# A change to a kernel

A Trainium2 kernel in Tile. Each change is traced through the code before it is run; then its result is given, and at the end why.

## The inputs

From the reference program:

~~~python
D_MODEL = 1024
BATCH = 1
SEQ = 512
DEPTH = 1
CHUNK = 64
QBLOCK = 128
SB_HEADS = 8
SB_HEAD_DIM = 64
SB_WIDTH = SB_HEADS * SB_HEAD_DIM
HG_HEADS = 8
HG_KDIM = 64
HG_VDIM = 64
HG_WIDTH = HG_HEADS * HG_KDIM
HG_VWIDTH = HG_HEADS * HG_VDIM
N_BRANCHES = 2
N_GROUPS = 4
EXPERTS_PER_GROUP = 4
N_EXPERTS = N_GROUPS * EXPERTS_PER_GROUP
TOP_K_INNER = 2
D_EXPERT = 512
IN_COLS = 3 * SB_WIDTH + 2 * HG_WIDTH + 2 * HG_VWIDTH + N_BRANCHES * D_MODEL
EPS = 1e-6
MEM_LEN = 256
RET_HEADS = 8
RET_DK = 64
RET_DV = 64
RET_CHUNK = 128
RET_WIDTH = RET_HEADS * RET_DV
RET_THETA_BASE = 10000.0
DIFF_HEADS = 4
DIFF_DQK = 64
DIFF_DV = 2 * DIFF_DQK
DIFF_WIDTH = DIFF_HEADS * DIFF_DV
Q_BLOCK = 128
MIX_WIDTH = RET_WIDTH + DIFF_WIDTH
RET_QK_COLS = RET_HEADS * RET_DK
DIFF_QK_COLS = DIFF_HEADS * 2 * DIFF_DQK
IN_SIZES = (RET_QK_COLS, RET_QK_COLS, RET_WIDTH, RET_WIDTH, DIFF_QK_COLS, DIFF_QK_COLS, DIFF_WIDTH)
XATTN_HEADS = 4
XATTN_DH = D_MODEL // XATTN_HEADS
def setup_inputs(seed=0):
    out = dict(first_inputs(seed))
    for name, value in second_inputs(seed + 1).items():
        if name != "x":
            out[name + "_2"] = value
    return out
def setup_inputs(seed=0):
    import zlib
    import numpy as np
    out = dict(_drawn_inputs(seed))
    spreads = {}
    factors = {'hg_norm_g': 3.816,
     'b_router_group': 3.286,
     'b_router_expert': 4.951,
     'diff_q_gain_2': 5.593,
     'diff_k_gain_2': 4.491,
     'diff_subln_2': 6.119,
     'group_scale_2': 4.301,
     'norm_x_2': 8.0,
     'norm_mem_2': 8.0,
     'xq_gain_2': 8.0,
     'xk_gain_2': 8.0,
     'norm_ffn_2': 13.956}
    for name, (base, spread) in spreads.items():
        noise = np.random.default_rng([zlib.crc32(name.encode()), seed]).standard_normal(out[name].shape)
        drawn = base * np.exp(spread * noise) if base else spread * noise
        out[name] = __import__('jax').numpy.asarray(drawn.astype(out[name].dtype))
    for name, factor in factors.items():
        out[name] = (out[name] * factor).astype(out[name].dtype)
    return out
~~~

## The kernel

This version passes the check below. Parts that the changes do not touch are left out, as marked.

~~~python
import math
from contextlib import ExitStack
import numpy as np
import concourse.bass as bass
import concourse.tile as tile
from concourse import mybir
F32 = mybir.dt.float32
F32R = mybir.dt.float32r
BF = mybir.dt.bfloat16
U8 = mybir.dt.uint8
I32 = mybir.dt.int32
AF = mybir.ActivationFunctionType
OP = mybir.AluOpType
AX = mybir.AxisListType.X
# ... lines 15 to 17 left out
S = 512
NT = 4
# ... lines 20 to 29 left out
def shape_constants():
    p = np.arange(128)[:, None]
    f = np.arange(128)[None, :]
    c = {}
    f32 = np.float32
    c["ident"] = (p == f).astype(f32)
    c["ones64"] = (p // 64 == f // 64).astype(f32)
    c["tri"] = (p >= f).astype(f32)
    c["strict"] = (p < f).astype(f32)
    c["neg_sb"] = np.where(p >= f, f32(NEG), f32(0))
    c["neg_df"] = np.where(f > p, f32(NEG), f32(0))
    c["slot"] = np.broadcast_to(f, (128, 128)).astype(f32)
    blk = np.broadcast_to(np.arange(4)[None, :, None], (128, 4, 1))
    pos = np.broadcast_to(p[:, :, None], (128, 4, 1))
    c["tok"] = np.concatenate([pos, blk, np.ones_like(blk)], 2).reshape(128, 12).astype(f32)
    c["spare"] = (S + p).astype(f32)
    c["eid"] = np.broadcast_to(np.arange(16)[None, :], (128, 16)).astype(f32)
    names = ["ident", "ones64", "tri", "strict", "neg_sb", "neg_df", "slot", "tok", "eid", "spare"]
# ... lines 48 to 51 left out
    small = np.ascontiguousarray(np.concatenate([c[n] for n in names], 1), dtype=f32)
    t = np.arange(S)
    seg = np.broadcast_to((t % 128 != 0)[None, :], (128, S)).astype(f32)
    u = np.arange(S)[None, :] - p
    rel = np.where(u >= 0, u, 1e9).astype(f32)
    half = 32
    inv = (f32(1.0) / (f32(10000.0) ** np.linspace(0.0, 1.0, half, dtype=f32))).astype(f32)
    ang = (t.astype(f32)[:, None] * inv[None, :]).astype(f32)
    cos = np.cos(ang).astype(f32).T
    sin = np.sin(ang).astype(f32).T
    ct = np.concatenate([cos, cos, cos, cos], 0)
    st = np.concatenate([-sin, sin, -sin, sin], 0)
    big = np.ascontiguousarray(np.concatenate([seg, rel, ct, st], 1), dtype=f32)
    masks = []
    for m in (1, 2, 4, 8, 16):
        masks.append((p // (2 * m) == np.arange(64)[None, :] // m) & (p % (2 * m) < m))
    lev = np.ascontiguousarray(np.concatenate(masks, 1), dtype=f32)
    return {"c_small": small, "c_big": big, "c_mask": lev}, off
# ... lines 70 to 72 left out
def body(tc, a, out):
    nc = tc.nc
    V, A, T, G = nc.vector, nc.scalar, nc.tensor, nc.gpsimd
    es = ExitStack()
    def pool(name, bufs, side=None, space=None, stack=None):
# ... lines 78 to 86 left out
                          reason="order")
    cp = pool("cp", 1)
    sp = pool("sp", 2)
    wp = pool("wp", 1)
    hp = pool("hp", 1)
    ps = pool("ps", 1, space=PSUM)
    dp = pool("dp", 1, space=DRAM)
    banks = [ExitStack(), None]
# ... lines 95 to 101 stand in the diff
        return ps.tile([128, 512], F32, name=name, tag=tag, bufs=2)
    def psum2():
        return banks[1][0].tile([128, 2, 512], F32, name="ps2", tag="at2", bufs=banks[1][2])
    def new_hT():
        return (hp.tile([128, 8, S], F32R, name="hTh"), hp.tile([128, 8, S], F32R, name="hTl"))
    x_in = a["x"][0]
    st1 = ExitStack()
    jp = pool("j1", 2, side="right", stack=st1)
# ... lines 110 to 112 left out
    def gain_row(n):
        g = sp.tile([128, D], F32, name="gain", bufs=1)
        nc.scalar.dma_start(g, bcast_row(a[n], D))
        return g
    xin = [jp.tile([128, D], F32, name="xin", bufs=4) for _ in range(NT)]
    g1 = sp.tile([128, D], F32, name="gain", bufs=1)
# ... lines 119 to 122 left out
    for t in range(1, NT):
        nc.sync.dma_start(xin[t], x_in[t * 128:(t + 1) * 128, :])
        if t > 1:
            raw0.append(wp.tile([128, 8, 128], F32, name="wraw", tag="wraw", bufs=3))
# ... lines 127 to 132 left out
    epsc = cp.tile([128, 1], F32, name="epsc")
    V.memset(epsc, EPS)
    onec = cp.tile([128, 1], F32, name="onec")
# ... lines 136 to 139 left out
    ident = cp.tile([128, 128], F32, name="ident")
    V.tensor_copy(ident, cs("ident"))
    CE = 1024
    def split(src, nk, ncol, raw=None, after=None, new=None, tags=(("whi", 4), ("wlo", 4))):
# ... lines 144 to 146 left out
            w = new(nk, ncol) if new else wp.tile([128, nk, ncol], F32, name="wraw", tag="wraw", bufs=3)
            nc.sync.dma_start(w, src)
        hi, lo = (wp.tile([128, nk, ncol], F32R, name=t, tag=t, bufs=n) for t, n in tags)
        i1 = A.copy(hi, w)
# ... lines 151 to 157 left out
    def load(w2, k0, nk, c0, ncol, after=None, new=None):
# ... lines 159 to 162 left out
    def mm3(o, lh, ll, rh, rl, first, last):
        T.matmul(o, lh, rh, start=first, stop=False)
        T.matmul(o, lh, rl, start=False, stop=False)
        T.matmul(o, ll, rh, start=False, stop=last)
    def ws(w2, nk, c0, ntile, x, n, evac, lead=0, raws=()):
# ... lines 168 to 170 left out
        for j in range(ntile):
# ... lines 172 to 177 left out
            cc = slice((j % per) * 128, (j % per) * 128 + 128)
            if j < lead:
                if j == 0:
                    firsts = []
                o = psum("mm")
                firsts.append((o, wh, wl, cc))
                if j == lead - 1:
                    for hf in range(2):
                        t0, t1 = hf * n // 2, (hf + 1) * n // 2
                        for o, wh, wl, cc in firsts:
                            for k in range(nk):
                                mm3(o[:, t0:t1], wh[:, k, cc], wl[:, k, cc], xh[k][:, t0:t1], xl[k][:, t0:t1],
# ... lines 190 to 193 left out
            o = psum("mm")
            for k in range(nk):
                mm3(o[:, :n], wh[:, k, cc], wl[:, k, cc], xh[k][:, :n], xl[k][:, :n], k == 0, k == nk - 1)
            evac(j, o[:, :n])
    def ts(w2, nk, c0, ntok, x, evac, by_token=True, tag="mm", after=None, korder=None, new=None):
        xh, xl = parts(x)
        kk = CE // 512
        ks = korder or list(range(0, nk, kk))
        def part(o, w, k0, t):
            wh, wl = w
            for k in range(kk):
                mm3(o, xh[k0 + k][:, t * 128:(t + 1) * 128], xl[k0 + k][:, t * 128:(t + 1) * 128],
                    wh[:, k, :], wl[:, k, :], k0 == ks[0] and k == 0, k0 == ks[-1] and k == kk - 1)
        if by_token:
            ch = [load(w2, k0, kk, c0, 512, after, new) for k0 in ks]
            for t in range(ntok):
                o = psum(tag)
# ... lines 211 to 213 left out
        else:
            o = [psum(tag[t] if isinstance(tag, list) else tag) for t in range(ntok)]
            for k0 in ks:
                w = load(w2, k0, kk, c0, 512, after, new)
# ... lines 218 to 221 left out
    def hilo(hi, lo, src):
        A.copy(hi, src)
        last_lo[:] = [V.tensor_sub(lo, src, hi.bitcast(F32))]
    last_lo = []
    def normed(xrow, g, p, pre=None):
        ss = sp.tile([128, 1], F32, name="ss", bufs=4)
        lr = sp.tile([128, 1], F32, name="lnr", bufs=4)
        q = sp.tile([128, 1], F32, name="rstd", bufs=4)
        j = p.tile([128, D], F32, name="hn", bufs=2)
        if pre is None:
            A.activation(j, xrow, AF.Square, accum_out=ss)
        else:
            A.activation(j[:, 512:], xrow[:, 512:], AF.Square, accum_out=ss)
        A.activation(lr, ss, AF.Ln, bias=epsc if pre is None else pre, scale=1.0 / D)
        A.activation(q, lr, AF.Exp, scale=-0.5)
        h = p.tile([128, D], F32, name="hn", bufs=2)
        for c in (0, 512):
            V.scalar_tensor_tensor(h[:, c:c + 512], xrow[:, c:c + 512], q, g[:, c:c + 512], op0=OP.mult, op1=OP.mult)
        return h
    def half_ss(xrow, p):
        ss = sp.tile([128, 1], F32, name="ss", bufs=4)
        j = p.tile([128, 512], F32, name="hj", bufs=1)
        A.activation(j, xrow[:, :512], AF.Square, accum_out=ss)
        pre = sp.tile([128, 1], F32, name="pre", bufs=4)
        V.tensor_scalar(pre, ss, 1.0 / D, EPS, op0=OP.mult, op1=OP.add)
        return pre
    def transposed(h, t, put, tag="tp"):
        for c0 in (0, 4):
            o = psum(tag).rearrange("p (c t) -> p c t", c=4)
            for c in range(4):
                T.transpose(o[:, c, :], h[:, (c0 + c) * 128:(c0 + c + 1) * 128], ident)
# ... lines 253 to 257 left out
    def rms_bcast(m, n, p, w=S, rbufs=2, name="rb"):
        q = p.tile([128, S], F32, name=name, bufs=rbufs)[:, :w]
        A.activation(q, m, AF.Ln, bias=epsc, scale=1.0 / n)
        A.activation(q, q, AF.Exp, scale=-0.5)
        return q
    def sums(tag, ones, *sq):
        w = sq[0].shape[1]
        m = psum2()[:, 0, :w] if tag == "at2" else psum(tag)[:, :w]
        for i, q in enumerate(sq):
            T.matmul(m, ones, q, start=(i == 0), stop=(i == len(sq) - 1))
        return m
# ... lines 269 to 271 left out
    ones64r = cp.tile([128, 128], F32R, name="ones64r")
    order(V.tensor_copy(ones64r, cs("ones64")), last_lo[0])
    ones64 = ones64r.bitcast(F32)
    eid = cp.tile([128, 16], F32, name="eid")
    order(V.tensor_copy(eid, cs("eid")), last_lo[0])
    spare = cp.tile([128, 1], F32, name="spare")
    order(V.tensor_copy(spare, cs("spare")), last_lo[0])
    rows = ip.tile([128, 128], F32, name="rows")
    G.memset(rows, 0.0)
# ... lines 281 to 292 left out
        r += 1
    pr = psum("tp")
    T.transpose(pr[:, :128], rows, ident)
    cols = cp.tile([128, 128], F32, name="cols")
    order(V.tensor_copy(cols, pr[:, :128]), last_lo[0])
    def col(n, i=0):
        return cols[:, RO[n] + i:RO[n] + i + 1]
    identb = cp.tile([128, 128], BF, name="identb")
# ... lines 301 to 307 stand in the diff
    slotb = cp.tile([128, 128], BF, name="slotb")
    order(V.tensor_copy(slotb, cs("slot")), last_lo[0])
    tokb = cp.tile([128, NT, 3], BF, name="tokb")
    order(V.tensor_copy(tokb, cs("tok").rearrange("p (b c) -> p b c", c=3)), last_lo[0])
    onesb = cp.tile([128, 128], BF, name="onesb")
    G.memset(onesb, 1.0)
    tri = cp.tile([128, 128], F32R, name="tri")
    order(V.tensor_copy(tri, cs("tri")), last_lo[0])
    onesr = cp.tile([128, 128], F32R, name="onesr")
    order(V.tensor_copy(onesr, onesb), last_lo[0])
    onesf = onesr.bitcast(F32)
    lo_ = RO["hg_lb_logits"]
    l0, l1 = cols[:, lo_:lo_ + 4], cols[:, lo_ + 4:lo_ + 8]
    lbt = cp.tile([128, 5, 4], F32, name="lbt")
# ... lines 322 to 325 left out
    A.activation(lbt[:, 1:3, :], lbt[:, 1:3, :], AF.Exp)
    V.tensor_add(lmx, le0, le1)
    V.reciprocal(lmx, lmx)
    V.tensor_mul(lb, le0, lmx)
    V.tensor_scalar(oml, lb, -1.0, 1.0, op0=OP.mult, op1=OP.add)
# ... lines 331 to 335 left out
    ls = cp.tile([128, 2], F32, name="ls")
    V.reduce_sum(ls, lp, axis=AX)
    A.activation(ls, ls, AF.Exp)
    lam = cp.tile([128, 1], F32, name="lam")
    V.scalar_tensor_tensor(lam, ls[:, 0:1], 0.2, ls[:, 1:2], op0=OP.add, op1=OP.subtract)
    gdf = cp.tile([128, 4], F32, name="gdf")
    V.tensor_scalar(gdf, cols[:, RO["group_scale_2"] + 4:RO["group_scale_2"] + 8], col("diff_subln_2"), 1.0 - 0.2,
                    op0=OP.mult, op1=OP.mult)
    gq8 = cp.tile([128, 1], F32, name="gq8")
    V.tensor_scalar(gq8, col("diff_q_gain_2"), 0.125, None, op0=OP.mult)
    ini.close()
    st1.close()
    at = ExitStack()
    yp = pool("yp", 1, stack=at)
    yhg = [yp.tile([128, 4, S], F32R, name=f"yhg{i}") for i in range(2)]
    ysb = [yp.tile([128, 4, S], F32R, name=f"ysb{i}") for i in range(2)]
    slp = pool("slp", 1, stack=at)
    def slot(name):
        return slp.tile([128, S], F32, name=name, tag="sl", bufs=NSL)
    w_in = a["w_in"][0]
    hgst = ExitStack()
    hg = pool("hg", 1, side="right", stack=hgst)
    segf = hg.tile([128, S], F32, name="lf", bufs=1)
    nc.scalar.dma_start(segf, a["c_big"][:, 0:S])
    seg = hg.tile([128, S], BF, name="seg")
    V.tensor_copy(seg, segf)
    mk = hg.tile([128, 5, 8, 64], U8, name="mk")
    mf = hg.tile([128, S], F32, name="lf", bufs=1)[:, :320]
    nc.scalar.dma_start(mf, a["c_mask"])
    V.tensor_copy(mk, mf.rearrange("p (m f) -> p m f", f=64)[:, :, None, :].to_broadcast([128, 5, 8, 64]))
    hq, hk, hc, hv = {}, {}, {}, {}
    hgt = hg.tile([128, 4, S], F32, name="hgt")
    def ev_f(t, o):
        s = slot("hk")
        hk[t] = s
# ... lines 371 to 381 stand in the diff
        hv[t] = slot("hv")
        A.copy(hv[t], o)
    ws(w_in, 8, 2048, 4, hT, S, ev_f, lead=2, raws=raw0)
    ws(w_in, 8, 1536, 4, hT, S, ev_q)
    pre_le = ln_exp_tables()
    for t in range(4):
        lf = hg.tile([128, S], F32, name="lf", bufs=1)
        order(A.activation(lf, hk[t], AF.Ln), pre_le)
        hc[t] = slot("hc")
        V.tensor_tensor_scan(hc[t], seg, lf, 0.0, op0=OP.mult, op1=OP.add)
        V.tensor_scalar(hk[t], hk[t], -1.0, 1.0, op0=OP.mult, op1=OP.add)
    ts(w_in, 8, 2560, 4, hT, ev_i)
    ws(w_in, 8, 3072, 4, hT, S, ev_g)
# ... lines 395 to 403 stand in the diff
    def blocks(ap):
        return ap.rearrange("p (b t) -> p b t", b=4)
    turn = [0]
    def hgrn_pair(t):
# ... lines 408 to 419 stand in the diff
            K_, Q_ = KT[i], QT[i]
            ng = S // (2 * m)
            cv = halves(cum, m)
            e = hg.tile([128, S], F32, name="e", bufs=2)
            ev = halves(e, m)
            ref = cv[:, :, 0, m - 1:m].to_broadcast([128, ng, m])
            V.tensor_sub(ev[:, :, 1, :], cv[:, :, 1, :], ref)
            if m > 1:
                V.tensor_sub(ev[:, :, 0, :], ref, cv[:, :, 0, :])
                A.activation(e, e, AF.Exp)
                V.tensor_mul(halves(K_, m)[:, :, 0, :], halves(k, m)[:, :, 0, :], ev[:, :, 0, :])
# ... lines 431 to 453 stand in the diff
        e = hg.tile([128, S], F32, name="e", bufs=2)
        for b in range(3):
            cc = slice(b * 128, (b + 1) * 128)
            A.activation(e[:, cc], cum[:, cc], AF.Exp, scale=-1.0, bias=tot[b])
        V.tensor_mul(K_[:, 0:384], k[:, 0:384], e[:, 0:384])
        dec = hg.tile([128, 2, 1], F32, name="dec", bufs=2)
        A.activation(dec, blocks(cum)[:, 1:3, 127:128], AF.Exp)
# ... lines 461 to 475 stand in the diff
            for h in range(2):
                p_ = slice(64 * h, 64 * h + 64)
                if b == 0:
                    V.tensor_copy(st[p_, 0, p_], kv[p_, 0, p_])
                else:
                    V.scalar_tensor_tensor(st[p_, b, p_], st[p_, b - 1, p_], dec[p_, b - 1, :], kv[p_, b, p_],
                                           op0=OP.mult, op1=OP.add)
        o = psum("tp")
        for b in range(4):
            cc = slice(b * 128, (b + 1) * 128)
            if b:
                T.matmul(o[:, cc], st[:, b - 1, :], qd[:, (b - 1) * 128:b * 128], start=False, stop=False)
            for h in range(2):
                T.matmul(o[64 * h:64 * h + 64, cc], hv[b][:, (2 * t + h) * 64:(2 * t + h + 1) * 64], std[:, h, b, :],
# ... lines 490 to 496 stand in the diff
        hilo(yhg[0][:, t, :], yhg[1][:, t, :], y)
    for t in range(4):
        hgrn_pair(t)
    sq_, sk_, sv_ = {}, {}, {}
    def ev_sq(t0):
        def f(t, o):
            for h in range(2):
                q = slot("sq")
                sq_[2 * (t0 + t) + h] = q
                G.memset(q[64 - 64 * h:128 - 64 * h, :], 0.0)
                A.activation(q[64 * h:64 * h + 64, :], o[64 * h:64 * h + 64, :], AF.Copy, scale=0.125)
        return f
    def ev_sk(t0):
        def f(t, o):
            sk_[t0 + t] = slot("sk")
            last_sk[:] = [A.copy(sk_[t0 + t], o)]
        return f
    def ev_sv(t, o):
        sv_[t] = slot("sv")
        A.copy(sv_[t], o)
    last_sk = []
    ts(w_in, 8, 1024, 4, hT, ev_sv)
    for t in range(4):
        ws(w_in, 8, t * 128, 1, hT, S, ev_sq(t))
        ws(w_in, 8, 512 + t * 128, 1, hT, S, ev_sk(t))
    hgst.close()
# ... lines 523 to 528 stand in the diff
        t = h // 2
        z = sb.tile([128, 1280], F32, name="z", bufs=2)
        ph = sb.tile([128, 1280], F32R, name="ph", bufs=2)
        pl = sb.tile([128, 1280], F32R, name="pl", bufs=2)
        for j in range(4):
            n = S - 128 * j
            cc = slice(COL[j], COL[j + 1])
            o = psum("at")[:, :n]
            T.matmul(o, sk_[t][:, j * 128:(j + 1) * 128], sq_[h][:, j * 128:], start=True, stop=False)
            T.matmul(o[:, :128], identb, negsb, start=False, stop=True)
            V.tensor_copy(z[:, cc], o)
            e = sb.tile([128, S], F32, name="ea", bufs=3)[:, :n]
            A.activation(e, o, AF.Abs)
            A.activation(e, e, AF.Exp, scale=-1.0)
            A.activation(e, e, AF.Ln, bias=onec)
            V.scalar_tensor_tensor(e, z[:, cc], 0.0, e, op0=OP.max, op1=OP.add)
            hilo(ph[:, cc], pl[:, cc], e)
        y = psum("tp", name="ysbp")
        for j in range(4):
            n = S - 128 * j
            cc = slice(COL[j], COL[j + 1])
            o = psum("at")[:, :n]
            for i in range(j, 4):
                m = tri if i == j else onesr
                ci = slice(COL[i], COL[i + 1])
                oo = o[:, (i - j) * 128:]
                T.matmul(oo, m, ph[:, ci], start=(i == j), stop=False)
                T.matmul(oo, m, pl[:, ci], start=False, stop=(i == 3))
            w = sb.tile([128, S], F32, name="ea", bufs=3)[:, :n]
            V.tensor_sub(w, z[:, cc], o)
            last_exp[:] = [A.activation(w, w, AF.Exp)]
            T.matmul(y[64 * (h % 2):64 * (h % 2) + 64, 128 * j:], sv_[j][:, h * 64:(h + 1) * 64], w,
# ... lines 561 to 566 left out
    def ev_gate(key):
        def f(t, o):
            n = t + (8 if key == "h" else 0)
            gt[key, t] = slot("gt") if n not in GX else slp2.tile([128, S], F32, name="gt2", bufs=len(GX))
            order(A.copy(gt[key, t], o), last_sk[0])
# ... lines 572 to 609 left out
    at.close()
    def residual_product(w2, xT, p, then, tag="at", korder=None):
# ... lines 612 to 640 left out
            return wp.tile([128, nk, ncol], F32, name="wraw", tag="wraw", bufs=3)
# ... lines 642 to 648 left out
    G.memset(zz, 0.0)
# ... lines 650 to 658 left out
    def route_block(t, pre):
# ... lines 660 to 663 left out
        def put(c0, t_, o):
            A.copy(tT[:, c0:c0 + 4, :], o)
        transposed(h, t, put)
        pl_ = psum("at")
        for k in range(8):
            T.matmul(pl_[:20, :128], wr[:, k, :], tT[:, k, :], start=(k == 0), stop=(k == 7))
        lgT = rp.tile([20, 128], F32, name="lgT", bufs=2)
        V.tensor_scalar(lgT, pl_[:20, :128], br, None, op0=OP.add)
        pq = psum("at")
        T.transpose(pq[:, :20], lgT, ident[:20, :20])
# ... lines 674 to 679 left out
    def place(v):
        c = rt([NT, 4, 4])
        V.tensor_tensor(c, v[:, :, None, :].to_broadcast([128, NT, 4, 4]),
                        v[:, :, :, None].to_broadcast([128, NT, 4, 4]), op=OP.is_gt)
        for j in range(1, 4):
            V.tensor_tensor(c[:, :, j, :j], v[:, :, :j], v[:, :, j:j + 1].to_broadcast([128, NT, j]), op=OP.is_ge)
        r = rt([NT, 4])
        V.reduce_sum(r, c, axis=AX)
# ... lines 688 to 690 left out
    V.tensor_scalar(og, place(gl), 0.0, None, op0=OP.is_equal)
    em = rt([NT, 4, 4])
    V.tensor_mul(em, el.rearrange("p b (g j) -> p b g j", g=4), og[:, :, :, None].to_broadcast([128, NT, 4, 4]))
    ing = rt([NT, 4])
    V.reduce_sum(ing, em.rearrange("p b g j -> p b j g"), axis=AX)
    pl = place(ing)
    def of_group(q, o_):
        V.tensor_mul(q.rearrange("p b (g j) -> p b g j", g=4), og[:, :, :, None].to_broadcast([128, NT, 4, 4]),
                     o_[:, :, None, :].to_broadcast([128, NT, 4, 4]))
    both = rt([NT, 4])
    V.tensor_scalar(both, pl, 1.5, None, op0=OP.is_lt)
    oab = rk.tile([128, NT, 16], BF, name="oab")
    of_group(oab, both)
    pk = psum("at")
    for b in range(NT):
        for c in range(b):
            T.matmul(pk[:, b * 16:(b + 1) * 16], onesb, oab[:, c, :], start=(c == 0), stop=False)
        T.matmul(pk[:, b * 16:(b + 1) * 16], strictb, oab[:, b, :], start=(b == 0), stop=True)
    rank = pk[:, :64].rearrange("p (b e) -> p b e", b=NT)
    mrank = rt([NT, 16])
    V.scalar_tensor_tensor(mrank, rank, 1.0, oab, op0=OP.add, op1=OP.mult)
    V.tensor_scalar(mrank, mrank, -1.0, None, op0=OP.add)
    gm = rt([NT])
    V.reduce_max(gm, gl, axis=AX)
    gd = rt([NT, 4])
    V.tensor_sub(gd, gl, gm[:, :, None].to_broadcast([128, NT, 4]))
    A.activation(gd, gd, AF.Exp)
    wgrp = rt([NT])
    V.reduce_sum(wgrp, gd, axis=AX)
    oh, mm_ = [], []
    for i in range(2):
        o_ = rt([NT, 4])
        V.tensor_scalar(o_, pl, float(i), None, op0=OP.is_equal)
        oh.append(rt([NT, 16]))
# ... lines 725 to 728 left out
        V.reduce_sum(mm_[i], m_, axis=AX)
# ... lines 730 to 733 left out
    V.tensor_scalar(den, dd, 1.0, None, op0=OP.add)
# ... lines 735 to 777 left out
    V.tensor_scalar(nov, cnt, float(CAP), None, op0=OP.is_gt)
    for lim in range(2 * CAP, S, CAP):
        V.tensor_scalar(tmp, cnt, float(lim), None, op0=OP.is_gt)
        V.tensor_add(nov, nov, tmp)
    ovi = rt([16])
    V.tensor_tensor_scan(ovi, onesf[:, :16], nov, 0.0, op0=OP.mult, op1=OP.add)
# ... lines 784 to 790 left out
    def ev_k(t, o):
        A.copy(knT[:, t, :], o)
# ... lines 793 to 795 left out
        if t % 2:
            rb = rk.tile([128, 256], F32, name="krb", bufs=2)
            A.activation(rb, sums("tp", onesf, kraw[t - 1], q), AF.Ln, bias=epsc, scale=1.0 / 256)
            A.activation(rb, rb, AF.Exp, scale=-0.5)
            for i in range(2):
                kn = knT[:, t - 1 + i, :]
                V.scalar_tensor_tensor(kn, kn, col("xk_gain_2", i), rb, op0=OP.mult, op1=OP.mult)
    def ev_v(c0):
        def f(t, o):
            A.copy(mv[:, t, c0:c0 + 512], o)
# ... lines 806 to 811 left out
    def fetch(ix, i):
        G.indirect_dma_start(out=XG[:CAP, i, :], out_offset=None, in_=xn_d[:, :],
                             in_offset=bass.IndirectOffsetOnAxis(ap=ix, axis=0))
    def prep(j, i):
        xg = XG[:CAP, j, :]
        for c0 in (0, 4):
            o = psum("at")[:, :4 * CAP].rearrange("p (c t) -> p c t", c=4)
            for c in range(4):
                T.transpose(o[:, c, :], xg[:, (c0 + c) * 128:(c0 + c + 1) * 128], ident[:CAP, :CAP])
            hilo(XT[:, 2 * i, c0:c0 + 4, :], XT[:, 2 * i + 1, c0:c0 + 4, :], o)
    def expert(wsrc, ix, wcol, i, then=None):
# ... lines 823 to 826 left out
        for wn in ("w_exp_gate", "w_exp_up"):
            o = psum("mm")[:CAP, :]
# ... lines 829 to 832 left out
            gu.append(o)
# ... lines 834 to 838 left out
        last_silu[:] = [A.activation(act, gu[0], AF.Silu)]
# ... lines 840 to 842 left out
        def turn():
            o = psum("tp")[:, :4 * CAP].rearrange("p (c t) -> p c t", c=4)
            for c in range(4):
                T.transpose(o[:, c, :], act[:, c * 128:(c + 1) * 128], ident[:CAP, :CAP])
            hilo(ah, al, o)
        def down():
            oo = [psum("at")[:CAP, :] for _ in range(2)]
# ... lines 850 to 854 left out
            for c in range(2):
                A.activation(yo[:, c * 512:(c + 1) * 512], oo[c], AF.Copy, scale=wcol)
            G.indirect_dma_start(out=xa_d[:, :], out_offset=bass.IndirectOffsetOnAxis(ap=ix, axis=0),
# ... lines 858 to 887 left out
    def further_blocks():
        with tc.If(nb > 0):
            it = rk.tile([128, 1], F32, name="it")
            V.memset(it, 0.0)
            with tc.For_i(0, nb, 1):
                sel = rk.tile([128, 16], F32, name="sel")
                s2 = rk.tile([128, 16], F32, name="s2")
                V.tensor_scalar(sel, ovb, it, None, op0=OP.is_le)
                V.tensor_scalar(s2, ovi, it, None, op0=OP.is_gt)
                V.tensor_mul(sel, sel, s2)
                q3 = rk.tile([128, 3], F32, name="q3")
                V.tensor_mul(s2, sel, eid)
                V.reduce_sum(q3[:, 0:1], s2, axis=AX)
                V.tensor_mul(s2, sel, ovb)
                V.reduce_sum(q3[:, 1:2], s2, axis=AX)
                V.tensor_sub(q3[:, 1:2], it, q3[:, 1:2])
                V.tensor_scalar(q3[:, 1:2], q3[:, 1:2], float(CAP), float(CAP), op0=OP.mult, op1=OP.add)
                ms = rk.tile([128, NT, 16], F32, name="ms")
                V.tensor_mul(ms, mrank, sel[:, None, :].to_broadcast([128, NT, 16]))
                mb = rk.tile([128, NT], F32, name="mb")
                V.reduce_sum(mb, ms, axis=AX)
                V.tensor_scalar(mb, mb, q3[:, 1:2], None, op0=OP.subtract)
                two = rk.tile([128, NT, 6], F32, name="two")
                for c in range(6):
                    V.tensor_mul(ms, tw[:, :, :, c], sel[:, None, :].to_broadcast([128, NT, 16]))
                    V.reduce_sum(two[:, :, c], ms, axis=AX)
                twb = rk.tile([128, NT, 6], BF, name="twb")
                V.tensor_copy(twb, two)
                pi = psum("tp")[:CAP, :6]
                for b in range(NT):
                    eq = rk.tile([128, CAP], BF, name="eqs", bufs=8)
                    V.tensor_scalar(eq, slotb[:, :CAP], mb[:, b:b + 1], None, op0=OP.is_equal)
                    T.matmul(pi, eq, twb[:, b, :], start=(b == 0), stop=(b == NT - 1))
# ... lines 921 to 969 left out
        nc.gpsimd.dma_start(xv, xa_d[t * 128:(t + 1) * 128, :])
        x2 = normed(xv, gf, cb)
        nc.gpsimd.dma_start(x2_d[t * 128:(t + 1) * 128, :], x2)
        transposed(normed(x2, gn, cb), t, put_hT(hT))
    cst.close()
    est.close()
    mixp = ExitStack()
# ... lines 977 to 990 stand in the diff
        q = tmp_(name, 1)
        A.activation(q, o, AF.Square)
        hl = [tb.tile([128, S], F32R, name=name + n, bufs=2 if name == "sq" else 1) for n in "hl"]
        hilo(*hl, q)
        return sums(tag, ones, *hl)
    def qk_norm(o):
        raw = tmp_("raw", 4)
        V.tensor_copy(raw, o)
        return raw, rms_bcast(sq_sums("tp", ones64r, o, "sq"), 64, tb)
    def ev_dq(c):
        def f(t, o):
            raw, rb = qk_norm(o)
            dqn[c + t] = slot2("dq")
            V.scalar_tensor_tensor(dqn[c + t], raw, gq8, rb, op0=OP.mult, op1=OP.mult)
        return f
    def ev_dk(c):
        def f(t, o):
            raw, rb = qk_norm(o)
            dkn[c + t] = slot2("dk")
            V.scalar_tensor_tensor(dkn[c + t], raw, col("diff_k_gain_2"), rb, op0=OP.mult, op1=OP.mult)
        return f
    def ev_dv(t, o):
        dvn[t] = slot2("dv")
        A.copy(dvn[t], o)
    def diff_head(h):
# ... lines 1016 to 1044 stand in the diff
            mx[i][4 + h] = mp.tile([128, S], F32R, name="mxd", tag="mxd", bufs=8)
        hilo(mx[0][4 + h], mx[1][4 + h], y)
    ts(w2, 8, 3072, 4, hT, ev_dv)
    for c in (0, 2):
        ws(w2, 8, 2048 + c * 128, 2, hT, S, ev_dq(c))
        ws(w2, 8, 2560 + c * 128, 2, hT, S, ev_dk(c))
        for h in (c, c + 1):
            diff_head(h)
    tabs = tb.tile([128, 3, S], F32, name="tabs")
    nc.scalar.dma_start(tabs, a["c_big"][:, S:4 * S].rearrange("p (i t) -> p i t", i=3))
    rel, ct, st_ = tabs[:, 0, :], tabs[:, 1, :], tabs[:, 2, :]
    rv, rq, rk_ = {}, {}, {}
    rg = {}
    def ev_rv(t, o):
        rv[t] = slot2("rv")
        A.copy(rv[t], o)
    def ev_rg(t, o):
        rg[t] = slot2("rg")
        A.copy(rg[t], o)
    def rotated(o, scale):
        raw = tmp_("raw", 4)
        A.activation(raw, o, AF.Copy, scale=scale)
        sw = tmp_("sw", 2)
# ... lines 1068 to 1073 left out
    def ev_rq(c):
        def f(t, o):
            raw, sw = rotated(o, 1.0)
            rq[c + t] = slot2("rq")
            V.tensor_add(rq[c + t], raw, sw)
        return f
    def ev_rk(c):
        def f(t, o):
            raw, sw = rotated(o, 0.125)
            rk_[c + t] = slot2("rk")
            V.tensor_add(rk_[c + t], raw, sw)
        return f
# ... lines 1086 to 1105 stand in the diff
        for i in range(2):
            mx[i][t] = slot2("mxr", F32R)
        hilo(mx[0][t], mx[1][t], y)
    ts(w2, 8, 1024, 4, hT, ev_rv)
    for c in (0, 2):
        ws(w2, 8, c * 128, 2, hT, S, ev_rq(c))
        ws(w2, 8, 512 + c * 128, 2, hT, S, ev_rk(c))
        if c == 0:
            ws(w2, 8, 1536, 4, hT, S, ev_rg)
            for t in range(4):
                A.activation(rg[t], rg[t], AF.Silu)
            ln_exp_tables()
# ... lines 1118 to 1124 stand in the diff
    for t in range(NT):
        nc.gpsimd.dma_start(xr[:, t, :], x2_d[t * 128:(t + 1) * 128, :])
    def normed_product(w, xT, gname, korder=None):
        g = gain_row(gname)
        st = ExitStack()
        p = pool("nx", 1, side="right", stack=st)
        hT_ = new_hT()
        def then(t, pre):
            transposed(normed(xr[:, t, :], g, p, pre), t, put_hT(hT_))
        residual_product(w, xT, p, then, ["mm", "mm", "tp", "tp"], korder)
        st.close()
# ... lines 1136 to 1140 left out
    oT = (xa.tile([128, 8, S], F32R, name="xoh"), xa.tile([128, 8, S], F32R, name="xol"))
    qn = {}
    vh, vl = (xa.tile([128, 2, D], F32R, name=n) for n in ("vh", "vl"))
    def xtile(name, bufs, dt=F32):
        return xa.tile([128, S], dt, name=name, bufs=bufs)
    def ev_xq(t, o):
# ... lines 1147 to 1150 left out
        sh, sl = xtile("xsh", 2, F32R), xtile("xsl", 2, F32R)
        hilo(sh, sl, q)
        qn[t] = (raw, sh, sl)
        if t % 2:
            rb = rms_bcast(sums("tp", onesr, *qn[t - 1][1:], sh, sl), 256, xa, rbufs=1)
            for i in range(2):
                raw = qn[t - 1 + i][0]
                V.scalar_tensor_tensor(raw, raw, col("xq_gain_2", i), rb, op0=OP.mult, op1=OP.mult)
            x_head(t // 2)
    def x_head(h):
        pts = [psum("at") for _ in range(2)]
        for i2 in range(2):
            o = psum("at").rearrange("p (i m) -> p i m", i=2)
            for i in range(2):
                bb = slice((2 * i2 + i) * 128, (2 * i2 + i + 1) * 128)
                for c in range(2):
                    T.matmul(o[:, i, :], qn[2 * h + c][0][:, bb], knT[:, 2 * h + c, :], start=(c == 0), stop=(c == 1))
            mx_ = sp.tile([128, 2], F32, name="xmx", bufs=3)
            V.reduce_max(mx_, o, axis=AX)
            V.tensor_scalar(mx_, mx_, -1.0 / 16, None, op0=OP.mult)
            sm = sp.tile([128, 2], F32, name="xsm", bufs=3)
            p = xa.tile([128, 2, 256], F32, name="xp_", bufs=2)
            for i in range(2):
                A.activation(p[:, i, :], o[:, i, :], AF.Exp, bias=mx_[:, i:i + 1], scale=1.0 / 16,
                             accum_out=sm[:, i:i + 1])
            V.reciprocal(sm, sm)
            for i in range(2):
                b = 2 * i2 + i
                V.tensor_scalar(p[:, i, :], p[:, i, :], sm[:, i:i + 1], None, op0=OP.mult)
                for mb in range(2):
                    T.transpose(pts[mb][:, b * 128:(b + 1) * 128], p[:, i, mb * 128:(mb + 1) * 128], ident)
# ... lines 1182 to 1184 left out
        for mb in range(2):
            pT.append((xtile("xph", 2, F32R), xtile("xpl", 2, F32R)))
            hilo(*pT[-1], pts[mb])
        for c in range(2):
            o = psum("tp" if h < 3 else "at")
            cc = slice(h * 256 + c * 128, h * 256 + (c + 1) * 128)
            for mb in range(2):
                mm3(o, vh[:, mb, cc], vl[:, mb, cc], *pT[mb], mb == 0, mb == 1)
            hilo(oT[0][:, 2 * h + c, :], oT[1][:, 2 * h + c, :], o)
    ws(a["xq_2"][0], 8, 0, 8, hT, S, ev_xq, lead=2)
    hT = normed_product(a["xo_2"][0], oT, "norm_ffn_2")
# ... lines 1196 to 1201 left out
    def ev_fg(t, o):
        sg[t] = fp.tile([128, S], F32, name="fsg", bufs=1)
        A.activation(sg[t], o, AF.Silu)
# ... lines 1205 to 1221 left out
    ts(a["w_down_2"][0], NH, 0, 4, aT, ev_out(0), by_token=False, tag="at")
# ... lines 1223 to 1229 left out
def build(inputs):
# ... lines 1231 to 1233 left out
    for name, arr in list(inputs.items()) + list(CONSTS.items()):
        arr = np.ascontiguousarray(arr)
# ... lines 1236 to 1247 left out
~~~

## The check

Each version is built for the chip and then run in the instruction-level simulator with its race detector on. The run must end, and the outputs must be finite and agree with the reference within bounds. A version can fail by a data race, a semaphore race, a deadlock, NaN or inf, wrong values, a read of memory that it has not written, or a refusal by the build. The simulator fills memory that was never written with NaN and refuses most reads of bytes that still belong to an earlier tile. Tile gives a tile its slot at its first write; tiles of one tag take their slots in the order in which the code first writes them, while other ready work may be reordered; a deadlock over slots is found when the kernel is built.

## Change 1, to the kernel above

~~~diff
--- before.py
+++ after.py
@@ -95,7 +95,7 @@
     def four_banks(name, pairs=0):
         banks[0].close()
         banks[1] = (pool(name, 1, space=PSUM, stack=banks[0]), 4 - 2 * pairs, pairs)
-    four_banks("at0")
+    four_banks("at0", 2)
     def psum(tag, name="ps"):
         if tag == "at":
             return banks[1][0].tile([128, 512], F32, name=name, tag="at", bufs=banks[1][1])
@@ -301,7 +301,7 @@
     order(V.tensor_copy(identb, ident), last_lo[0])
     negsb = cp.tile([128, 128], BF, name="negsb")
     order(V.tensor_copy(negsb, cs("neg_sb")), last_lo[0])
-    negdf = cp.tile([128, 128], F32, name="negdf")
+    negdf = cp.tile([128, 128], BF, name="negdf")
     order(V.tensor_copy(negdf, cs("neg_df")), last_lo[0])
     strictb = cp.tile([128, 128], BF, name="strictb")
     order(V.tensor_copy(strictb, cs("strict")), last_lo[0])
@@ -371,11 +371,8 @@
         A.activation(s, o, AF.Sigmoid)
         V.tensor_scalar(s, s, oml[:, t:t + 1], lb[:, t:t + 1], op0=OP.mult, op1=OP.add)
     def ev_q(t, o):
-        for h in range(2):
-            q = slot("hq")
-            hq[2 * t + h] = q
-            G.memset(q[64 - 64 * h:128 - 64 * h, :], 0.0)
-            A.activation(q[64 * h:64 * h + 64, :], o[64 * h:64 * h + 64, :], AF.Silu)
+        hq[t] = slot("hq")
+        A.activation(hq[t], o, AF.Silu)
     def ev_g(t, o):
         A.copy(hgt[:, t, :], o)
     def ev_i(t, o):
@@ -395,9 +392,9 @@
     order(A.activation(hgt.rearrange("p t s -> p (t s)"), hgt.rearrange("p t s -> p (t s)"), AF.Silu), pre_le)
     ln_exp_tables()
     KT = [hg.tile([128, S], F32, name=f"KT{i}") for i in range(2)]
-    QT = [hg.tile([128, 2, 256], F32, name=f"QT{i}") for i in range(2)]
+    QT = [hg.tile([128, 256], F32, name=f"QT{i}") for i in range(2)]
     ST = [hg.tile([128, 3, 128], F32, name=f"ST{i}") for i in range(2)]
-    for z in KT + QT + ST:
+    for z in KT + ST:
         G.memset(z, 0.0)
     def halves(ap, m):
         return ap.rearrange("p (g h i) -> p g h i", h=2, i=m)
@@ -408,12 +405,14 @@
         std = hg.tile([128, 2, 4, 128], F32, name="std", bufs=2)
         cum, k = hc[t], hk[t]
         tot = [cum[:, b * 128 + 127:b * 128 + 128] for b in range(4)]
+        hs = [slice(64 * h, 64 * h + 64) for h in range(2)]
+        o = psum2().rearrange("p h (b t) -> p h b t", b=4)
+        for b in range(4):
+            cc = slice(b * 128, (b + 1) * 128)
+            for h in range(2):
+                T.matmul(o[:, h, b, :], k[hs[h], cc], hq[t][hs[h], cc], start=True, stop=True)
         for h in range(2):
-            o = blocks(psum("at"))
-            for b in range(4):
-                T.matmul(o[:, b, :], k[:, b * 128:(b + 1) * 128], hq[2 * t + h][:, b * 128:(b + 1) * 128],
-                         start=True, stop=True)
-            V.tensor_mul(std[:, h], o, ident[:, None, :].to_broadcast([128, 4, 128]))
+            V.tensor_mul(std[:, h], o[:, h], ident[:, None, :].to_broadcast([128, 4, 128]))
         for lev, m in enumerate((1, 2, 4, 8, 16, 32, 64)):
             i = turn[0] % 2
             turn[0] += 1
@@ -431,23 +430,20 @@
             else:
                 A.activation(ev[:, :, 1, :], ev[:, :, 1, :], AF.Exp)
                 V.tensor_copy(halves(K_, m)[:, :, 0, :], halves(k, m)[:, :, 0, :])
-            for h in range(2):
-                p_ = slice(64 * h, 64 * h + 64)
-                V.tensor_mul(Q_[p_, h, :].rearrange("p (g i) -> p g i", i=m),
-                             halves(hq[2 * t + h], m)[p_, :, 1, :], ev[p_, :, 1, :])
-            o = psum("at").rearrange("p (h t) -> p h t", h=2)
+            V.tensor_mul(Q_.rearrange("p (g i) -> p g i", i=m), halves(hq[t], m)[:, :, 1, :], ev[:, :, 1, :])
+            o = psum2()[:, :, :256]
             for b in range(4):
-                T.matmul(o[:, :, b * 64:(b + 1) * 64], K_[:, b * 128:(b + 1) * 128], Q_[:, :, b * 64:(b + 1) * 64],
-                         start=True, stop=True)
+                for h in range(2):
+                    T.matmul(o[:, h, b * 64:(b + 1) * 64], K_[hs[h], b * 128:(b + 1) * 128],
+                             Q_[hs[h], b * 64:(b + 1) * 64], start=True, stop=True)
             if m <= 16:
-                V.copy_predicated(halves(std.rearrange("p h b t -> p (h b t)"), m)[:, :, 1, :],
-                                  mk[:, lev].rearrange("p b (g i) -> p (b g) i", i=m),
-                                  o.rearrange("p h (g i) -> p (h g) i", i=m))
+                V.copy_predicated(std.rearrange("p h b (g two i) -> p h (b g) two i", two=2, i=m)[:, :, :, 1, :],
+                                  mk[:, lev].rearrange("p (h b) (g i) -> p h (b g) i", h=2, i=m),
+                                  o.rearrange("p h (g i) -> p h g i", i=m))
             else:
-                sv = std.rearrange("p h b t -> p (h b) t")
-                ob = o.rearrange("p h (b t) -> p (h b) t", b=4)
+                ob = o.rearrange("p h (b t) -> p h b t", b=4)
                 for s0 in range(0, 128, 2 * m):
-                    A.copy(sv[s0:s0 + m, :, s0 + m:s0 + 2 * m], ob[s0:s0 + m, :, s0 // 2:s0 // 2 + m])
+                    A.copy(std[s0:s0 + m, :, :, s0 + m:s0 + 2 * m], ob[s0:s0 + m, :, :, s0 // 2:s0 // 2 + m])
         i = turn[0] % 2
         turn[0] += 1
         K_, st = KT[i], ST[t % 2]
@@ -461,15 +457,14 @@
         e = hg.tile([128, S], F32, name="e", bufs=2)
         A.activation(e[:, 0:384], cum[:, 128:512], AF.Exp)
         qd = hg.tile([128, 384], F32, name="qd", bufs=1)
-        for h in range(2):
-            p_ = slice(64 * h, 64 * h + 64)
-            V.tensor_mul(qd[p_, :], hq[2 * t + h][p_, 128:512], e[p_, 0:384])
-        kp = psum("at")[:, 0:384]
+        V.tensor_mul(qd, hq[t][:, 128:512], e[:, 0:384])
+        kk = psum2()
+        kp = kk[:, 0, 0:384]
         for b in range(3):
             T.transpose(kp[:, b * 128:(b + 1) * 128], K_[:, b * 128:(b + 1) * 128], ident)
         kt = hg.tile([128, 384], F32, name="kt", bufs=1)
         A.copy(kt, kp)
-        kv = blocks(psum("at"))
+        kv = blocks(kk[:, 1, :])
         for b in range(3):
             T.matmul(kv[:, b, :], kt[:, b * 128:(b + 1) * 128], hv[b][:, t * 128:(t + 1) * 128], start=True, stop=True)
         for b in range(3):
@@ -490,7 +485,7 @@
                          start=(b == 0), stop=(b == 3))
         sq = hg.tile([128, S], F32, name="sq", bufs=1)
         A.activation(sq, o, AF.Square)
-        rb = rms_bcast(sums("at", ones64, sq), 64, hg, rbufs=1)
+        rb = rms_bcast(sums("at2", ones64, sq), 64, hg, rbufs=1)
         y = hg.tile([128, S], F32, name="sq", bufs=1)
         V.scalar_tensor_tensor(y, o, col("hg_norm_g", t), rb, op0=OP.mult, op1=OP.mult)
         V.tensor_mul(y, y, hgt[:, t, :])
@@ -523,6 +518,7 @@
     slp2 = pool("slp2", 1, stack=at)
     sbst = ExitStack()
     sb = pool("sb", 1, side="right", stack=sbst)
+    four_banks("at1")
     COL = [0, 512, 896, 1152, 1280]
     last_exp = []
     def sb_head(h):
@@ -977,14 +973,11 @@
     mp = pool("mp", 1, stack=mixp)
     mx = ([None] * 8, [None] * 8)
     def slot2(name, dt=F32):
-        return mp.tile([128, S], dt, name=name, tag="s2", bufs=15)
+        return mp.tile([128, S], dt, name=name, tag="s2", bufs=16)
     tst = ExitStack()
     tb = pool("tb", 1, side="right", stack=tst)
     def tmp_(name, bufs):
         return tb.tile([128, S], F32, name=name, tag=name, bufs=bufs)
-    four_banks("at1", 2)
-    def pair_(name, bufs):
-        return tb.tile([128, 2, S], F32, name=name, tag=name, bufs=bufs)
     w2 = a["w_in_2"][0]
     dqn, dkn, dvn = {}, {}, {}
     def sq_sums(tag, ones, o, name):
@@ -1016,29 +1009,31 @@
         oT = psum("tp")
         for i in range(4):
             n = 128 * (i + 1)
-            o = psum2()
+            pp, st = [], []
             for m in range(2):
-                ms = slice(64 * m, 64 * m + 64)
-                T.matmul(o[:, m, :n], dqn[h][ms, i * 128:(i + 1) * 128], dkn[h][ms, :n], start=True, stop=True)
-            V.tensor_add(o[:, :, n - 128:n], o[:, :, n - 128:n], negdf[:, None, :].to_broadcast([128, 2, 128]))
-            st = sp.tile([128, 2, 3], F32, name="dmx", bufs=4)
-            V.reduce_max(st[:, :, 0], o[:, :, :n], axis=AX)
-            V.tensor_scalar(st[:, :, 0], st[:, :, 0], -1.0, None, op0=OP.mult)
-            pp = pair_("pp", 3)[:, :, :n]
-            for m in range(2):
-                A.activation(pp[:, m], o[:, m, :n], AF.Exp, bias=st[:, m, 0:1], accum_out=st[:, m, 1:2])
-            V.reciprocal(st[:, :, 2], st[:, :, 1])
-            V.tensor_scalar(pp[:, 1], pp[:, 1], st[:, 1, 2:3], lam, op0=OP.mult, op1=OP.mult)
-            V.scalar_tensor_tensor(pp[:, 0], pp[:, 0], st[:, 0, 2:3], pp[:, 1], op0=OP.mult, op1=OP.subtract)
-            pt = o[:, 0, :n]
+                o = psum("at")[:, :n]
+                T.matmul(o, dqn[h][64 * m:64 * m + 64, i * 128:(i + 1) * 128], dkn[h][64 * m:64 * m + 64, :n],
+                         start=True, stop=False)
+                T.matmul(o[:, n - 128:], identb, negdf, start=False, stop=True)
+                mx_ = sp.tile([128, 3], F32, name="dmx", bufs=6)
+                V.reduce_max(mx_[:, 0:1], o, axis=AX)
+                V.tensor_scalar(mx_[:, 0:1], mx_[:, 0:1], -1.0, None, op0=OP.mult)
+                p = tmp_("pp", 4)[:, :n]
+                A.activation(p, o, AF.Exp, bias=mx_[:, 0:1], accum_out=mx_[:, 1:2])
+                V.reciprocal(mx_[:, 2:3], mx_[:, 1:2])
+                pp.append(p)
+                st.append(mx_)
+            V.tensor_scalar(pp[1], pp[1], st[1][:, 2:3], lam, op0=OP.mult, op1=OP.mult)
+            V.scalar_tensor_tensor(pp[0], pp[0], st[0][:, 2:3], pp[1], op0=OP.mult, op1=OP.subtract)
+            pt = psum("at")[:, :n]
             for j in range(i + 1):
-                T.transpose(pt[:, j * 128:(j + 1) * 128], pp[:, 0, j * 128:(j + 1) * 128], ident)
+                T.transpose(pt[:, j * 128:(j + 1) * 128], pp[0][:, j * 128:(j + 1) * 128], ident)
             aT = tmp_("aT", 2)[:, :n]
             A.copy(aT, pt)
             for j in range(i + 1):
                 T.matmul(oT[:, i * 128:(i + 1) * 128], dvn[j][:, h * 128:(h + 1) * 128], aT[:, j * 128:(j + 1) * 128],
                          start=(j == 0), stop=(j == i))
-        rb = rms_bcast(sq_sums("at2", onesr, oT, "hsq"), 128, tb, rbufs=1, name="hrb")
+        rb = rms_bcast(sq_sums("at", onesr, oT, "hsq"), 128, tb, rbufs=1, name="hrb")
         y = tmp_("hsq", 1)
         V.scalar_tensor_tensor(y, oT, gdf[:, h:h + 1], rb, op0=OP.mult, op1=OP.mult)
         for i in range(2):
@@ -1086,20 +1081,21 @@
     def ret_pair(t):
         o = psum("tp")
         hs = [slice(64 * h, 64 * h + 64) for h in range(2)]
-        dec = pair_("dec", 1)
+        dec = [tmp_("dec", 2) for _ in range(2)]
         for h in range(2):
-            A.activation(dec[:, h], rel, AF.Exp, scale=float(np.float32(math.log1p(-2.0 ** (-5.0 - 2 * t - h)))))
+            A.activation(dec[h], rel, AF.Exp, scale=float(np.float32(math.log1p(-2.0 ** (-5.0 - 2 * t - h)))))
         for j in range(4):
             n = S - 128 * j
-            p = psum2()[:, :, :n]
+            p = [psum("at")[:, :n] for _ in range(2)]
             for h in range(2):
-                T.matmul(p[:, h], rk_[t][hs[h], j * 128:(j + 1) * 128], rq[t][hs[h], j * 128:], start=True, stop=True)
-            w = pair_("pp", 3)[:, :, :n]
-            V.tensor_mul(w, p, dec[:, :, :n])
+                T.matmul(p[h], rk_[t][hs[h], j * 128:(j + 1) * 128], rq[t][hs[h], j * 128:], start=True, stop=True)
+            w = [tmp_("pp", 4)[:, :n] for _ in range(2)]
             for h in range(2):
-                T.matmul(o[hs[h], 128 * j:], rv[j][:, (2 * t + h) * 64:(2 * t + h + 1) * 64], w[:, h],
+                V.tensor_mul(w[h], p[h], dec[h][:, :n])
+            for h in range(2):
+                T.matmul(o[hs[h], 128 * j:], rv[j][:, (2 * t + h) * 64:(2 * t + h + 1) * 64], w[h],
                          start=(j == 0), stop=(j == 3))
-        rb = rms_bcast(sq_sums("at2", ones64r, o, "hsq"), 64, tb, rbufs=1, name="hrb")
+        rb = rms_bcast(sq_sums("at", ones64r, o, "hsq"), 64, tb, rbufs=1, name="hrb")
         y = tmp_("hsq", 1)
         V.scalar_tensor_tensor(y, o, col("group_scale_2", t), rb, op0=OP.mult, op1=OP.mult)
         V.tensor_mul(y, y, rg[t])
@@ -1118,7 +1114,6 @@
         for t in (c, c + 1):
             ret_pair(t)
     tst.close()
-    four_banks("at2")
     xp2 = ExitStack()
     xp = pool("xp2", 1, side="right", stack=xp2)
     xr = xp.tile([128, NT, D], F32, name="xr2")
~~~

### Trace

1. The hunks, in order.
 - `four_banks("at0", 2)`: the pool now gives 0 `at` slots and 2 two-bank `at2` slots.
 - `negdf`: F32 becomes BF.
 - `ev_q`: one `hq` slot per pair instead of two zero-padded ones (tag `sl`).
 - `QT`: `[128,2,256]` becomes `[128,256]`, and its memset goes.
 - `hgrn_pair` diagonal: `psum2`, 64-row operands.
 - Levels: `psum2`, 64-row matmuls, new views for `copy_predicated` and `A.copy`.
 - `qd`, `kp`, `kv`: one multiply; `kp` and `kv` are the two banks of one `kk`.
 - `sums("at2", ...)` in `hgrn_pair`.
 - `four_banks("at1")` after the `sb` pool opens.
 - `slot2` bufs 15 to 16; `pair_` and the old `four_banks("at1", 2)` removed.
 - `diff_head`: single `at` banks, mask added by a matmul, tags `pp` 4 and `dmx` 6.
 - `ret_pair`: single `at` banks, `dec` 2, `pp` 4.
 - `four_banks("at2")` removed.

2. PSUM count. `ps` holds `mm` and `tp` at 2 bufs each, 4 banks. `at0` holds 2 slots of `[128,2,512]` F32, 2 × 4 KiB per partition, 4 banks. The total is 8, and the skill's PSUM page gives 8. After `four_banks("at1")`, pairs is 0, so there are 4 `at` slots, again 8 in all.

3. Does anything ask for `psum("at")` while its bufs is 0? The printed code up to `four_banks("at1")`: `transposed` defaults to `tp`, `pr = psum("tp")`, `ws` and `ts` default to `mm`, `hgrn_pair` uses `psum2` five ways and `tp` for its output. Every old `at` in `hgrn_pair` appears as a removed line. Some setup lines are left out and cannot be judged. Conversely, does anything ask for `psum2` after `at1`? `diff_head`, `ret_pair` and both `sq_sums("at2", ...)` calls are rewritten to `at`; between `sb_head` and the diff part the old pool had 0 `at2` slots, so nothing there could have used it. The removed `at2` reopening gave (4, 0), the state `at1` already has.

4. `hq`. Formerly head h had zeros in the other 64 partitions. Now `A.activation(hq[t], o, AF.Silu)` writes all 128 partitions of the slot. Readers: `hq[t][hs[h], cc]`, `halves(hq[t], m)[:, :, 1, :]`, `hq[t][:, 128:512]`; all are keyed by t in 0..3. No reader of `hq[2 * t + h]` remains in the printed code. The zero padding restricted the contraction to head h; slicing both operands to `hs[h]` does the same. Slots: hk 4, hq 4, hc 4, hv 4 = 16 live against 20 before with NSL unchanged, so pressure only falls.

5. `QT` without a memset: is any column read unwritten? At m=1, `Q_.rearrange("p (g i) -> p g i", i=1)` has g=256; `halves(hq[t],1)` has 512/2 = 256 groups. At m=16, 16 groups of 16; at m=64, 4 groups of 64. All 256 columns and 128 partitions are written at each level before the matmul. `KT` keeps its memset, needed since only its lower halves are written per level; stale halves are finite and are not selected by the masks.

6. Level matmul: `K_[hs[h], 128 cols]` by `Q_[hs[h], 64 cols]` into `o[:, h, b*64:...]`, 128 partitions. Heads 0 and 1 are different row tiles. Could they meet in one bank, where row tiles may collide? `o` is `psum2()[:, :, :256]`, h steps 512 fp32 = 2 KiB, so h=0 fills one bank and h=1 the next. The same holds for the diagonal, where four 128-column blocks fill each bank. Every matmul is its own start/stop group on disjoint columns, so `first_mm` clearing the bank's bits loses nothing.

7. Views at `copy_predicated`. m=1: `std` as p h (b g) two i: b step 128, g step 2, 64 groups per b, 64×2=128, so (b g) merges to 256; result [128,2,256,1]. `mk[:, lev]`: (h b)=8, b step 64, g step 1: [128,2,256,1]. `o`: [128,2,256,1]. m=16: 4 groups × 4 = 16, giving [128,2,16,16] on all three. Mask h indexes 0..3 and 4..7 of the 8 identical copies. Three free dims on a two-tensor VectorE op also occur in `place`. Only one tensor input is in PSUM. Shapes agree.

8. m=32: s0 = 0, 64; out `std[s0:s0+32, :, :, s0+32:s0+64]` is [32,2,4,32]; in `ob[..., s0//2:s0//2+32]`, columns 0..31 and 32..63 of 64. m=64: s0=0, [64,2,4,64]. These match the packed odd halves in Q. ScalarE reads two banks in one access; the skill's advanced-details page says a single instruction may read several banks on trn2.

9. `kk`: transposes go to bank 0, `A.copy(kt, kp)` reads it, then `kv` matmuls write bank 1 and VectorE reads them. Bank 1 has no earlier writer in this tile. With 2 slots, the order last-level `o`, `kk`, `sums` never needs three held at once: each is released by reads that precede the need for the next but one. No cycle.

10. `four_banks("at1")` closes `at0` after all `hgrn_pair` work is traced. `sb_head` is the next `at` user; the `sv/sq/sk` products between use `mm`. Slots there wait on the release of the old tiles.

11. `diff_head`. `T.matmul(o, dqn[h][64m..], dkn[h][64m.., :n], start=True, stop=False)` writes n columns; then `T.matmul(o[:, n-128:], identb, negdf, start=False, stop=True)` adds NEG above the diagonal. i=0: n=128, whole width. i=3: columns 384..511. The bits were set by the first matmul, so the second adds. `negdf` is `[query, key]`, masked where f > p; `identb.T @ negdf` is `negdf`. Its BF cast is the same as `negsb`'s, from the same NEG, and the product with 0 stays finite.

12. Do the 64-row and the 128-row matmul count as different row tiles in one bank? The full one uses every row, including the 64 the first one used; the skill's TensorE page allows overlap for distinct row groups and states that matmuls start and complete in program order. The measured collision was between row tiles of one tiling mode. These share rows, so the pair is not that case, though the skill does not measure mixed modes. This stays as a residual risk. m=0 and m=1 sit in separate `at` tiles.

13. `at` use per i: two `o`, one `pt`, of 4. `pp` 4 gives two trips; `dmx` 6 gives three. `pt` needs only a slot released by earlier exps. Reduce, negate, exp with `accum_out`, reciprocal: the columns 0, 1, 2 are each written before being read. Formula unchanged.

14. `ret_pair`: `p`, `w` and `dec` lists per head; `dec[h]` full, sliced to n. Two `at` slots per j. Same product.

15. Space: `pp` 12 KiB to 8, `dec` 4 to 4, `s2` +2, `QT` −2, `negdf` −256 B, `dmx` tiny. No pool pair grows.

16. Weighing: index algebra, bank separation and slot order all close. The riskiest new access is the bf16 mask matmul into a bank just written by a 64-row matmul; shared rows and program-order completion close it. Unseen setup lines that might use `at` are the other risk. The forecast is a pass.

Verdict before the run: it passes the check (chance of passing: 80 in 100).

### Result

The version passed the check.

## Why change 1 passed

A near version deadlocked:

~~~text
DeadlockException: Deadlock detected!
Tile gain_3670 (needed by I-3671, InstDMACopy from kernel.py::115) is waiting for a slot of tag 'gain' (without tag= or offset=, a tile's tag is its name) of pool 'sp' (bufs=1); all of that tag's slots are held by gain_3606.
Tile ps_2010 (needed by I-2011, InstMatmult from kernel.py::532) is waiting for a slot of tag 'at' of pool 'at0'.
[cut]
~~~

From that version to this one (the hunks that bear on the fault; 5 others are left out):

~~~diff
--- before.py
+++ after.py
@@ -519,4 +519,5 @@
     sbst = ExitStack()
     sb = pool("sb", 1, side="right", stack=sbst)
+    four_banks("at1")
     COL = [0, 512, 896, 1152, 1280]
     last_exp = []
@@ -973,12 +974,9 @@
     mx = ([None] * 8, [None] * 8)
     def slot2(name, dt=F32):
-        return mp.tile([128, S], dt, name=name, tag="s2", bufs=15)
+        return mp.tile([128, S], dt, name=name, tag="s2", bufs=16)
     tst = ExitStack()
     tb = pool("tb", 1, side="right", stack=tst)
     def tmp_(name, bufs):
         return tb.tile([128, S], F32, name=name, tag=name, bufs=bufs)
-    four_banks("at1", 2)
-    def pair_(name, bufs):
-        return tb.tile([128, 2, S], F32, name=name, tag=name, bufs=bufs)
     w2 = a["w_in_2"][0]
     dqn, dkn, dvn = {}, {}, {}
~~~

The place most likely to break is the bank switch. `four_banks("at0", 2)` opens a pool and stores beside it `4 - 2 * pairs` = 0 slots for `at` and 2 for `at2`, which suits `hgrn_pair`, now all `psum2`, `sums("at2", ...)` and `tp`. The next part, `sb_head`, still asks `o = psum("at")[:, :n]`. The added `four_banks("at1")`, placed before it, closes `at0` and reopens with 4 `at` slots and 0 pairs. Nothing later in the printed code asks for `at2`.

The near version lacks that line; its `four_banks("at1", 2)` stands only in the diff-attention part. So `sb_head` still draws on `at0`. The message names exactly that: `ps_2010`, needed by `I-2011`, an `InstMatmult`, waits for tag `at` of pool `at0`. The source line fits the first `T.matmul` in `sb_head`. No holder is printed for it, as fits a tag with no slots. `gain_3670` waiting on `gain_3606` is likely a knock-on.

The deciding rule comes from the code's slot arithmetic and the message: a tile whose tag has zero slots can never be placed. The build stops, so nothing reaches a chip.

The trace in hindsight. Steps 3 and 10 decided it: step 3 asks whether anything requests `at` while its count is 0, and step 10 finds `sb_head` as the next `at` user after `four_banks("at1")`.

Step 3 is false in "uses `psum2` five ways": the printed `hgrn_pair` uses it four ways (diagonal, levels, `kk`, and `sums("at2", ...)`); five is the number of old `at` uses removed.

The slot, bank and byte counts in steps 2, 4, 7, 13 and 15 recount correctly. Step 15's "No pool pair grows" is false: `mp` grows by 2 KiB per partition, and after `tst.close()` it stands beside `xp2`, which does not shrink; the pass shows that the room was there. Step 3 rested partly on left-out setup lines; the pass settles that none needs `at` from `at0`. Step 12's mixed row-tile doubt is settled for the simulator only, not for the chip.

To carry over. When a change gives a pool tag zero slots for one phase, find the next code that asks for that tag and check that the pool is reopened with slots before it.
